# A change to a kernel

A Trainium2 kernel in Tile. Each change is traced through the code before it is run; then its result is given, and at the end why.

## The inputs

From the reference program:

~~~python
D_MODEL = 1024
BATCH = 1
SEQ = 512
DEPTH = 2
CHUNK = 64
Q_BLOCK = 128
N_A = DEPTH // 2
N_B = DEPTH - N_A
NORM_EPS = 1e-6
MLA_HEADS = D_MODEL // 128
MLA_NOPE = 128
MLA_ROPE = 64
MLA_V = 128
MLA_Q_LORA = (3 * D_MODEL) // 4
MLA_KV_LORA = D_MODEL // 2
MLA_THETA = 10000.0
MLA_GATE = MLA_HEADS * MLA_V
MLA_IN = MLA_Q_LORA + MLA_KV_LORA + MLA_ROPE + MLA_GATE
DIFF_HEADS = D_MODEL // 128
DIFF_QK = 64
DIFF_V = 2 * DIFF_QK
DIFF_ROT = DIFF_QK // 4
DIFF_THETA = 500000.0
DIFF_Q_WIDTH = DIFF_HEADS * 2 * DIFF_QK
DIFF_GATE = DIFF_HEADS * DIFF_V
DIFF_IN = DIFF_Q_WIDTH + DIFF_GATE
DIFF_KV = DIFF_HEADS * 2 * DIFF_QK + DIFF_HEADS * DIFF_V
kernel_name = "yoco_mla_diffattn_streaming_hybrid"
_drawn_inputs = setup_inputs
def setup_inputs(seed: int = 0) -> dict:
    key = jax.random.key(seed)
    ks = jax.random.split(key, 24)
    f32 = jnp.float32
    def w(k, shape, fan_in):
        return jax.random.normal(k, shape, f32) * (fan_in ** -0.5)
    def gain(k, shape):
        return 1.0 + 0.02 * jax.random.normal(k, shape, f32)
    x = jax.random.normal(ks[0], (BATCH, SEQ, D_MODEL), f32)
    start = jax.random.randint(ks[1], (BATCH, 1), 0, 4096, dtype=jnp.int32)
    positions = start + jnp.arange(SEQ, dtype=jnp.int32)[None, :]
    return {
        "x": x,
        "positions": positions,
        "a_pre_g": gain(ks[2], (N_A, D_MODEL)),
        "a_w_in": w(ks[3], (N_A, D_MODEL, MLA_IN), D_MODEL),
        "a_q_norm_g": gain(ks[4], (N_A, MLA_Q_LORA)),
        "a_w_uq": w(ks[5], (N_A, MLA_Q_LORA, MLA_HEADS * (MLA_NOPE + MLA_ROPE)), MLA_Q_LORA),
        "a_kv_norm_g": gain(ks[6], (N_A, MLA_KV_LORA)),
        "a_w_uk": w(ks[7], (N_A, MLA_KV_LORA, MLA_HEADS * MLA_NOPE), MLA_KV_LORA),
        "a_w_uv": w(ks[8], (N_A, MLA_KV_LORA, MLA_HEADS * MLA_V), MLA_KV_LORA),
        "a_w_o": w(ks[9], (N_A, MLA_HEADS * MLA_V, D_MODEL), MLA_HEADS * MLA_V),
        "a_post_g": gain(ks[10], (N_A, D_MODEL)),
        "b_kv_norm_g": gain(ks[11], (D_MODEL,)),
        "b_w_kv": w(ks[12], (D_MODEL, DIFF_KV), D_MODEL),
        "b_pre_g": gain(ks[13], (N_B, D_MODEL)),
        "b_w_in": w(ks[14], (N_B, D_MODEL, DIFF_IN), D_MODEL),
        "b_lambda": 0.1 * jax.random.normal(ks[15], (N_B, 4, DIFF_QK), f32),
        "b_subln_g": gain(ks[16], (N_B, DIFF_V)),
        "b_w_o": w(ks[17], (N_B, DIFF_HEADS * DIFF_V, D_MODEL), DIFF_HEADS * DIFF_V),
        "b_post_g": gain(ks[18], (N_B, D_MODEL)),
    }
def setup_inputs(seed=0):
    import zlib
    import numpy as np
    out = dict(_drawn_inputs(seed))
    spreads = {}
    factors = {'a_q_norm_g': 3.175,
     'a_post_g': 2.984,
     'b_kv_norm_g': 3.695,
     'b_pre_g': 3.72,
     'b_subln_g': 4.775,
     'b_post_g': 5.035}
    for name, (base, spread) in spreads.items():
        noise = np.random.default_rng([zlib.crc32(name.encode()), seed]).standard_normal(out[name].shape)
        drawn = base * np.exp(spread * noise) if base else spread * noise
        out[name] = __import__('jax').numpy.asarray(drawn.astype(out[name].dtype))
    for name, factor in factors.items():
        out[name] = (out[name] * factor).astype(out[name].dtype)
    return out
~~~

## The kernel

This version passes the check below. Parts that the changes do not touch are left out, as marked.

~~~python
import math
from contextlib import ExitStack
import numpy as np
import concourse.bacc as bacc
import concourse.bass as bass
import concourse.tile as tile
from concourse import mybir
from concourse.bass_utils import run_bass_kernel_spmd
from concourse.masks import make_identity
F32 = mybir.dt.float32
F32R = mybir.dt.float32r
I32 = mybir.dt.int32
AF = mybir.ActivationFunctionType
ALU = mybir.AluOpType
PSUM = bass.MemoryType.PSUM
DRAM = bass.MemoryType.DRAM
P = 128
S = 512
D = 1024
NT = S // P
KC = D // P
H = 8
EPS = 1e-6
NEG = -1e30
SCALE_A = (128 + 64) ** -0.5
SCALE_B = 64 ** -0.5
LAM_INIT = 0.8 - 0.6 * math.exp(-0.3 * 1)
OFF = [0, 128, 384, 768]
C_PRE, C_Q, C_KV, C_SUB = 0, 8, 14, 18
C_INV, C_SGN, C_ROT, C_REST = 19, 20, 21, 22
C_BKV, C_BPRE, NCOL = 23, 31, 39
SHUF_A = list(range(16, 32)) + list(range(16))
SHUF_B = list(range(8, 16)) + list(range(8)) + list(range(16, 32))
_TP = 2.0 * math.pi
def _short(v, bits):
    m, e = math.frexp(v)
    return math.floor(m * 2 ** bits) * 2.0 ** (e - bits)
PI1 = _short(_TP, 8)
PI2 = _short(_TP - PI1, 8)
PI3 = _short(_TP - PI1 - PI2, 8)
PI4 = _TP - PI1 - PI2 - PI3
WARM = 8
ROUND = 1.5 * 2 ** 23
def f(ap):
    return ap.bitcast(F32)
class Stream:
    def __init__(self, nc, raw, wh, wl):
        self.nc, self.rawp, self.pools = nc, raw, (wh, wl)
        self.units, self.raw, self.done = [], {}, {}
        self.n_load = self.n_split = self.n_get = 0
        self.eng = ("dve", "dve")
        self.first = {}
        self.tailed = set()
        self.cast = False
    def add(self, src, where=None, eng=None):
        self.units.append((src, where or self._tile, eng))
    def _tile(self, which, k):
        tag = ("wh", "wl")[which]
        return self.pools[which].tile([P, 1024], F32R, tag=tag, name=f"{tag}{k}")
    def load(self, upto):
        while self.n_load < min(upto, len(self.units)):
            k = self.n_load
            src = self.units[k][0]
            kc, m = src.shape[1], src.shape[2]
            t = self.first.pop(k) if k in self.first else self.rawp.tile([P, 1024], F32, tag="wr", name=f"wr{k}")
            v = t[:, :kc * m].rearrange("p (k m) -> p k m", k=kc)
            self.nc.sync.dma_start(v, src)
            self.raw[k] = v
            self.n_load += 1
    def split(self, upto):
        self.load(upto)
        while self.n_split < min(upto, len(self.units)):
            k = self.n_split
            to = [self.units[k][1](n, k) for n in range(2)]
            if to[0] is None:
                return
            raw = self.raw.pop(k)
            kc, m = raw.shape[1], raw.shape[2]
            if k in self.tailed:
                hi, lo = (t[:, None, :m + 64] for t in to)
                self.nc.vector.tensor_copy(hi[:, :, :m], raw)
                for a, o in ((0, lo[:, :, :m - 64]), (m - 64, hi[:, :, m:])):
                    v = slice(a, a + o.shape[2])
                    self.nc.vector.tensor_tensor(o, raw[:, :, v], f(hi[:, :, v]), op=ALU.subtract)
            else:
                hi, lo = (t[:, :kc * m].rearrange("p (k m) -> p k m", k=kc) for t in to)
                if self.cast:
                    self.nc.gpsimd.dma_start(hi, self.units[k][0])
                    self.nc.vector.tensor_tensor(lo, raw, f(hi), op=ALU.subtract)
                else:
                    split(self.nc, hi, lo, raw, *(self.units[k][2] or self.eng))
            self.done[k] = (hi, lo)
            self.n_split += 1
    def get(self):
        k = self.n_get
        self.split(k + 1)
        self.n_get += 1
        return self.done.pop(k)
    def ahead(self, n=2):
        self.load(self.n_get + n + 1)
        self.split(self.n_get + n)
def split(nc, hi, lo, src, eng="act", lo_eng="dve"):
    if eng == "act":
        nc.scalar.activation(hi, src, AF.Copy)
    elif eng == "pool":
        nc.gpsimd.tensor_scalar(hi, src, 1.0, 1.0, op0=ALU.mult, op1=ALU.mult)
    else:
        nc.vector.tensor_copy(hi, src)
    (nc.vector if lo_eng == "dve" else nc.gpsimd).tensor_tensor(lo, src, f(hi), op=ALU.subtract)
def body(tc, ins, outs, dbg=None):
    nc = tc.nc
    ctx = ExitStack()
    with ctx:
        _body(ctx, tc, nc, ins, outs, dbg or {})
def _body(ctx, tc, nc, ins, out, dbg):
    pool = lambda name, bufs, **k: ctx.enter_context(tc.tile_pool(name=name, bufs=bufs, **k))
# ... lines 117 to 127 left out
    drp = pool("dr", 1, space=DRAM)
    act, dve, gps, pe = nc.scalar, nc.vector, nc.gpsimd, nc.tensor
    def ps(name):
        return psp.tile([P, 512], F32, tag="ps", name=name)
    def big_t(name, dt=F32R):
        return big.tile([P, 8, 512], dt, tag="big", name=name)
    def hd_t(name, dt=F32R):
        return hd.tile([P, 512], dt, tag="hd", name=name)
    def tmp_t(name, dt=F32):
        return tmp.tile([P, 512], dt, tag="tmp", name=name)
    def tab_t(name):
        return tmp.tile([P, 512], F32, tag="tmp", name=name)
    def sm_t(name, n=4, bufs=None):
        return sm.tile([P, n], F32, tag=name, name=name, bufs=bufs)
    def dump(name, ap):
        if name in dbg:
            nc.sync.dma_start(dbg[name], ap)
    def mm3(o, w, x, first, last):
        pe.matmul(o, w[0], x[0], start=first, stop=False)
        pe.matmul(o, w[0], x[1], start=False, stop=False)
        pe.matmul(o, w[1], x[0], start=False, stop=last)
    cols = const.tile([P, NCOL], F32, name="cols")
# ... lines 150 to 153 left out
    def load_x(a, b):
        for kc in range(a, b):
            nc.sync.dma_start(xr[:, kc], ins["xT"][kc])
    def spare(which, k):
        if which:
            return epool.tile([P, 1280], F32R, tag="e", name=f"sp{k}_{which}")
        return ptp.tile([P, 1280], F32R, tag="pt", name=f"sp{k}_{which}")
    w1 = {}
    def add_wo(src):
        def second(p):
            ws.add(src[1, p], lambda which, k:
                   w1[which][:, 2 * p:2 * p + 2].rearrange("p a b -> p (a b)") if w1 else None)
        for p in range(3):
            ws.add(src[0, p])
            second(p)
        second(3)
        ws.add(src[0, 3])
    ws = Stream(nc, wrp, whp, wlp)
    ws.add(ins["w_g0"][0][:, :, :P])
    ws.add(ins["w_g0"][0][:, :, P:])
    for kc in range(1, KC):
        ws.add(ins["w_g0"][kc], spare if kc in (2, 3) else None)
    ws.tailed = set(range(1, KC + 1))
    for m in range(6):
        ws.add(ins["w_cq"][m])
    for m in range(8):
        ws.add(ins["w_za"][m])
    for n in range(2):
        for p in range(2):
            ws.add(ins["w_uv"][n, p])
    aorder = [("r", 0), ("q", 0), ("k", 0), ("k", 1), ("s", 0), ("q", 1), ("k", 2)]
    for h in range(H):
        aorder.append(("s", h + 1))
        if h + 2 < H and h % 2 == 0:
            aorder.append(("r", h + 2))
        aorder += [("q", h + 2), ("t", h), ("k", h + 3), ("p", h)] if h != 5 else [("t", h), ("q", h + 2), ("p", h)]
    aorder = [(nm, h) for nm, h in aorder if h < H]
    for nm, h in aorder:
        if nm in "rqk":
            ws.add({"r": ins["w_uqr"][h // 2], "q": ins["w_uqn"][h], "k": ins["w_uk"][h]}[nm])
    add_wo(ins["w_oa"])
    for n in range(2):
        for p in range(4):
            ws.add(ins["w_vb"][n, p], spare if n == 0 and p > 1 else None)
    border = [("k", 0), ("q", 0), ("k", 1), ("z", 0), ("s", 0), ("q", 1), ("k", 2), ("z", 1), ("z", 2), ("z", 3)]
    for h in range(H):
        border += [("s", h + 1), ("q", h + 2), ("t", h), ("k", h + 3)]
        border += [("z", z) for z in {1: [4], 3: [5], 5: [6, 7]}.get(h, [])]
        border.append(("p", h))
    border = [(nm, h) for nm, h in border if h < H]
    for nm, h in border:
        if nm in "kqz":
            ws.add(ins[f"w_{nm}b"][h], None, None if nm == "q" else ("pool", "pool"))
    add_wo(ins["w_ob"])
    wraw = big_t("wraw", F32).rearrange("p a b -> p (a b)")
    ws.first = {k: wraw[:, 576 * k - 576:576 * k] for k in range(2, 8)}
    ws.first[0], ws.first[1] = wraw[:, :P], wraw[:, P:576]
    load_x(0, 1)
    nc.sync.dma_start(cols, ins["cols"])
    ws.load(2)
    for kc in range(1, KC):
        load_x(kc, kc + 1)
        ws.load(kc + 2)
    nc.sync.dma_start(posi, bass.AP(ins["pos"].tensor, ins["pos"].offset, [[0, P], [1, S]]))
    ident = const.tile([P, P], F32, name="ident")
    make_identity(nc, ident)
    ones = const.tile([P, P], F32, name="ones")
    dve.memset(ones, 1.0)
    ones_r = const.tile([P, P], F32R, name="ones_r")
    gps.tensor_scalar(ones_r, ones, 1.0, 1.0, op0=ALU.mult, op1=ALU.mult)
    mask = const.tile([P, 512], F32, name="mask")
    gps.memset(mask, 0.0)
    gps.memset(mask[0:64, 448:512], NEG)
    ceps = const.tile([P, 2], F32, name="ceps")
    gps.memset(ceps[:, 0:1], EPS)
    gps.memset(ceps[:, 1:2], math.pi / 2)
    warm = ps("warm")
    for _ in range(WARM):
        pe.matmul(warm[:, :P], ones, ones, start=True, stop=True)
    eps_c, hpi_c = ceps[:, 0:1], ceps[:, 1:2]
    def col(c):
        return cols[:, c:c + 1]
    def rsqrt_rows(r, v2):
        act.activation(r, v2, AF.Ln, scale=2.0)
        act.activation(r, r, AF.Exp, scale=-0.5)
        t = tmp_t("nt")
        act.activation(t, r, AF.Square)
        dve.tensor_tensor(t, t, v2, op=ALU.mult)
        dve.scalar_tensor_tensor(r, t, 1.5, r, op0=ALU.subtract, op1=ALU.mult, reverse0=True)
    def rsqrt_cols(r, v2, n):
        act.activation(r, v2, AF.Ln, scale=2.0)
        act.activation(r, r, AF.Exp, scale=-0.5)
        t = sm_t(f"nt{n}", n)
        dve.tensor_tensor(t, r, r, op=ALU.mult)
        dve.tensor_tensor(t, t, v2, op=ALU.mult)
        dve.scalar_tensor_tensor(r, t, 1.5, r, op0=ALU.subtract, op1=ALU.mult, reverse0=True)
    acc_x = hd_t("acc_x", F32)
    g0 = [ps(f"g0_{m}") for m in range(5)]
    def exp_tables():
        tc.keep_in_program_order(act.preload_act_table_set("natural_log_exp_and_others"))
    def trig():
        tc.keep_in_program_order(act.preload_act_table_set("trig_and_small"))
        C, Sn, ang, n = tab_t("CA"), tab_t("SA"), tmp_t("ang"), tmp_t("n")
        posf = tmp_t("posf")
        dve.tensor_copy(posf, posi)
        dve.tensor_scalar(ang, posf, col(C_INV), None, op0=ALU.mult)
        dve.tensor_scalar(n, ang, 1.0 / _TP, ROUND, op0=ALU.mult, op1=ALU.add)
        dve.tensor_scalar(n, n, ROUND, None, op0=ALU.subtract)
        for part in (PI1, PI2, PI3, PI4):
            dve.scalar_tensor_tensor(ang, n, -part, ang, op0=ALU.mult, op1=ALU.add)
        dve.tensor_scalar(ang, ang, 3.1415925, -3.1415925, op0=ALU.min, op1=ALU.max)
        act.activation(Sn, ang, AF.Sin)
        act.activation(n, ang, AF.Abs)
        act.activation(C, n, AF.Sin, bias=hpi_c, scale=-1.0)
        dve.tensor_scalar(Sn, Sn, col(C_SGN), None, op0=ALU.mult)
        dve.tensor_scalar(C, C, col(C_ROT), col(C_REST), op0=ALU.mult, op1=ALU.add)
        other = []
        for t, name in ((C, "CB"), (Sn, "SB")):
            b = tab_t(name)
            for a in (0, 64):
                act.dma_start(b[a:a + 64], t[64:128])
            act.dma_start(t[64:128], t[0:64])
            other.append(b)
        return C, Sn, *other
    for kc in range(KC):
        for c in first if kc == 0 else [slice(0, 512)]:
            behind = act.activation(xh[:, kc, c], xr[:, kc, c], AF.Copy, scale=col(C_PRE + kc))
        dve.scalar_tensor_tensor(xl[:, kc], xr[:, kc], col(C_PRE + kc), f(xh[:, kc]),
                                 op0=ALU.mult, op1=ALU.subtract)
        g = [ws.get()]
        if kc == 0:
            g.append(ws.get())
        ws.ahead(3 if kc == 0 else 2)
        sq = acc_x if kc == 0 else hd_t("sqx", F32)
        with tc.issue_after(behind.ins):
            act.activation(sq, xr[:, kc], AF.Square)
        if kc:
            gps.tensor_tensor(acc_x, acc_x, sq, op=ALU.add)
        for m in range(5):
            gh, gl = g[1 if kc == 0 and m else 0]
            k = m - 1 if kc == 0 and m else m
            ms = slice(k * P, k * P + P)
            if kc == 0 and m == 0:
                for c in first:
                    pe.matmul(g0[m][:, c], gh[:, 0, ms], xh[:, kc, c], start=c is first[0], stop=False)
                pe.matmul(g0[m], gl[:, 0, ms], xh[:, kc], start=False, stop=False)
                pe.matmul(g0[m], gh[:, 0, ms], xl[:, kc], start=False, stop=False)
                continue
            if m == 4:
                for part in (xh, xl):
                    pe.matmul(g0[m], gh[:, 0, ms], part[:, kc], start=kc == 0 and part is xh, stop=kc == 7 and part is xl)
                continue
            mm3(g0[m], (gh[:, 0, ms], gl[:, 0, ms]), (xh[:, kc], xl[:, kc]), kc == 0, kc == 7)
    ws.cast = True
    def rope(src, C, Sn, shuf):
        a, b = tmp_t("ra"), tmp_t("rb")
        dve.stream_shuffle(b, src, shuf)
        dve.tensor_tensor(a, src, C, op=ALU.mult)
        gps.tensor_tensor(b, b, Sn, op=ALU.mult)
        dve.tensor_tensor(a, a, b, op=ALU.add)
        return a
# ... lines 315 to 321 left out
        wh, wl = ws.get()
        o = ps(f"cq{m}")
        for kc in range(KC):
            mm3(o, (wh[:, kc], wl[:, kc]), (xh[:, kc], xl[:, kc]), kc == 0, kc == KC - 1)
        act.activation(cqh[:, m], o, AF.Copy, scale=col(C_Q + m))
        sq = acc_q if m == 0 else tmp_t("sq")
# ... lines 328 to 337 left out
        sq = acc_kv if m == 0 else hd_t("sqkv", F32)
# ... lines 339 to 348 left out
    pe.matmul(ssx, ones_r, axh, start=True, stop=False)
    pe.matmul(ssx, ones_r, axl, start=False, stop=True)
# ... lines 351 to 356 left out
    pe.matmul(sskv, ones_r, akh, start=True, stop=False)
    pe.matmul(sskv, ones_r, akl, start=False, stop=True)
# ... lines 359 to 368 left out
    zg = big_t("za", F32)
    def za(m):
        wh, wl = ws.get()
        o = ps(f"za{m}")
        for kc in range(KC):
            mm3(o, (wh[:, kc], wl[:, kc]), (xh[:, kc], xl[:, kc]), kc == 0, kc == KC - 1)
        dve.tensor_tensor(zg[:, m], o, rx, op=ALU.mult)
        ws.ahead()
# ... lines 377 to 386 left out
    CA, SA, CB, SB = trig()
# ... lines 388 to 408 left out
    stacks = {}
    qk = {}
    def proj_a(nm, h):
        n, (xa, xb) = (4, (cnh, cnl)) if nm == "k" else (6, (cqh, cql))
        wh, wl = ws.get()
        o = ps(f"{nm}a{h}")
        for kc in range(n):
            mm3(o, (wh[:, kc], wl[:, kc]), (xa[:, kc], xb[:, kc]), kc == 0, kc == n - 1)
        if nm == "r":
            r = rope(o, CA, SA, SHUF_A)
            for g in range(2):
                st = hd_t(f"qs{h + g}")
                hi, lo = st[64 * g:64 * g + 64], st[64 - 64 * g:128 - 64 * g]
                rr = r[64 * g:64 * g + 64]
                act.activation(hi, rr, AF.Copy)
                dve.tensor_tensor(lo, rr, f(hi), op=ALU.subtract)
                stacks[h + g] = st
        else:
            hi, lo = hd_t(f"{nm}nh{h}"), hd_t(f"{nm}nl{h}")
            split(nc, hi, lo, o)
            qk[nm, h] = (hi, lo)
        ws.ahead()
    def softmax_part(h, tags, srcs, nscale):
        e = [epool.tile([P, 1280], F32, tag="e", name=f"e{tag}{h}") for tag in tags]
        st = [[sm_t(n + tag) for n in ("mx", "l", "ri")] for tag in tags]
        for i in range(NT):
            n = P * (i + 1)
            one = slice(i, i + 1)
            for et, (mx, l, _), src in zip(e, st, srcs):
                ev = et[:, OFF[i]:OFF[i] + n]
                o = src(i)
                last = dve.tensor_tensor_reduce(
                    out=ev, in0=o[:, :n], in1=mask[:, 512 - n:], op0=ALU.add, op1=ALU.min, scalar=-3 * NEG,
                    scale=nscale if isinstance(nscale, float) else nscale[:, one], accum_out=mx[:, one])
                act.activation(ev, ev, AF.Exp, bias=mx[:, one], scale=-1.0, accum_out=l[:, one])
        behind[h] = last.ins
        for _, l, ri in st:
            dve.reciprocal(ri, l)
        return [(et, x[2]) for et, x in zip(e, st)]
    behind = {}
    es = {}
    def scores_a(h):
        (qh, ql), (kh, kl) = qk.pop(("q", h)), qk.pop(("k", h))
        st = stacks.pop(h)
        def src(i):
            n = P * (i + 1)
            ti = slice(i * P, i * P + P)
            o = ps(f"sa{h}_{i}")
            mm3(o[:, :n], (qh[:, ti], ql[:, ti]), (kh[:, :n], kl[:, :n]), True, False)
            pe.matmul(o[:, :n], st[:, ti], krh[:, :n], start=False, stop=False)
            pe.matmul(o[:, :n], st[:, ti], krl[:, :n], start=False, stop=True)
            return o
        (e, ri), = softmax_part(h, "a", [src], nsB)
        for i in range(NT):
            ev = e[:, OFF[i]:OFF[i] + P * (i + 1)]
            gps.tensor_scalar(ev, ev, ri[:, i:i + 1], 1.0, op0=ALU.mult, op1=ALU.mult)
        es[h] = e
    PT = [(0, 0), (512, 1), (1024, 2), (896, 3)]
    def transposes(h):
        e = es.pop(h)
        b = [ps(f"pt{h}_{k}") for k in range(3)]
        where = [(b[0], 0), (b[1], 0), (b[2], 0), (b[1], 384)]
        for i in range(NT):
            for j in range(i + 1):
                t, o = where[j]
                pe.transpose(t[:, o + (i - j) * P:o + (i - j) * P + P],
                             e[:, OFF[i] + j * P:OFF[i] + j * P + P], ident)
        ph = ptp.tile([P, 1280], F32R, tag="pt", name=f"pth{h}")
        pl = ptp.tile([P, 1280], F32R, tag="pt", name=f"ptl{h}")
        for k, (o, n) in enumerate(((0, 512), (512, 512), (1024, 256))):
            split(nc, ph[:, o:o + n], pl[:, o:o + n], b[k][:, :n])
        return ph, pl
    def pv(h, p):
        o = ps(f"o{h}")
        hs = slice((h % 4) * P, (h % 4) * P + P)
        for j in range(NT):
            n = 512 - P * j
            off = PT[j][0]
            rhs = (p[0][:, off:off + n], p[1][:, off:off + n])
            v = (vh[:, 2 * j + h // 4, hs], vl[:, 2 * j + h // 4, hs])
            mm3(o[:, P * j:], v, rhs, j == 0, j == NT - 1)
        return o
    def gate_a(h, o):
        dve.tensor_tensor(zg[:, h], o, zg[:, h], op=ALU.mult)
    def split_og(zg, ogh, ogl, hs):
        for h in hs:
            split(nc, ogh[:, h], ogl[:, h], zg[:, h])
    def wo_half0(w, h, tiles):
        ogh, ogl = st["og"]
        for i in tiles:
            ti = slice(i * P, i * P + P)
            mm3(st["acc"][i], (ogh[:, h, ti], ogl[:, h, ti]), (w[0][:, h % 2], w[1][:, h % 2]), h == 0, h == H - 1)
    def wo_half1(o, i, w1, ogh, ogl, hs, c=slice(0, 512)):
        ti = slice(i * P, i * P + P)
        for h in hs:
            mm3(o[:, :c.stop - c.start], (ogh[:, h, ti], ogl[:, h, ti]), (w1[0][:, h, c], w1[1][:, h, c]), h == 0, h == H - 1)
    def rows(src, name, new=lambda n: hd_t(n, F32)):
        t = [new(name + "0"), new(name + "1")]
        for n in range(2):
            nc.sync.dma_start(t[n], src[n])
        return t
    def bcast_row(src, name):
        return rows([bass.AP(src.tensor, src.offset + 512 * n, [[0, P], [1, 512]]) for n in range(2)], name, tab_t)
    half_mean = math.sqrt(0.5 / D)
    def inv_norm(r, halves, junk):
        ss, v2 = sm_t("ss", 3), sm_t("v2", 1)
        for n, o in enumerate(halves):
            act.activation(junk[n], o, AF.Square, scale=half_mean, accum_out=ss[:, n:n + 1])
        for n in range(2, len(halves)):
            dve.tensor_tensor(ss[:, 0:1], ss[:, 0:1], ss[:, n - 1:n], op=ALU.add)
        n = len(halves) - 1
        dve.scalar_tensor_tensor(v2, ss[:, 0:1], 0.5 * EPS, ss[:, n:n + 1], op0=ALU.add, op1=ALU.add)
        rsqrt_cols(r, v2, 1)
    v3 = lambda a: a.rearrange("p (k t) -> p k t", k=4)
    def j3(a, like):
        return v3(a) if len(like.shape) == 3 else a[:, :like.shape[1]]
    def post(parts, done=None):
        r = sm_t("r", 1)
        inv_norm(r, [o for o, _, _, _ in parts], [j3(tmp_t("sq"), o) for o, _, _, _ in parts])
        for o, g, _, t in parts:
            dve.tensor_tensor(t, o, g, op=ALU.mult)
        for n, (_, _, res, t) in enumerate(parts):
            dve.scalar_tensor_tensor(res, t, r, res, op0=ALU.mult, op1=ALU.add)
            if done:
                done(n)
    st = {}
    def wo_pair(q):
        w = ws.get()
        for h in (2 * q, 2 * q + 1):
            wo_half0(w, h, range(NT))
        ws.ahead()
        for _ in range(2 if q == 2 else 1):
            ws.get()
            ws.ahead()
    pe_order = lambda: tc.manual_schedule(engines={mybir.EngineType.PE})
    def wo_end(norm, done, cut=False):
        w = ws.get()
        wo_tile(0, range(2))
        norm(6)
        split_og(zg, *st["og"], [6])
        wo_tile(0, range(2, 5))
        norm(7)
        split_og(zg, *st["og"], [7])
        wo_tile(0, range(5, 7))
        wo_half0(w, 6, range(NT))
        for i in range(NT):
            wo_half0(w, 7, [i])
            if cut and i == NT - 1:
                st["o1", i] = [ps(f"wo1_{i}_{k}")[:, :256] for k in range(2)]
                for o, c in zip(st["o1", i], LAST):
                    wo_half1(o, i, st["w1"], *st["og"], range(H), c)
            else:
                wo_tile(i, range(H) if i else [7])
            if i == 0:
                ws.ahead()
            done(i)
    LAST = [slice(0, 256), slice(256, 512)]
    def wo_tile(i, hs):
        if hs[0] == 0:
            st["o1", i] = ps(f"wo1_{i}")
        wo_half1(st["o1", i], i, st["w1"], *st["og"], hs)
    def attention(order, zg, proj, scores, norm, after):
        pt = {}
        for nm, h in order:
            if nm == "s":
                scores(h)
            elif nm == "t":
                if h == 6:
                    st["og"] = big_t("ogh"), big_t("ogl")
                    with tc.issue_after(behind[6]):
                        split_og(zg, *st["og"], range(5))
                    w1[0], w1[1] = st["w1"] = big_t("w1h"), big_t("w1l")
                    st["acc"] = [ps(f"wo0_{i}") for i in range(NT)]
                    wo_pair(0)
                pt[h] = transposes(h)
                if h == 6:
                    norm(5)
                    split_og(zg, *st["og"], [5])
                    wo_pair(1)
                if h == 7:
                    wo_pair(2)
            elif nm == "p":
                if 0 < h < 6:
                    norm(h - 1)
                after(h, pv(h, pt.pop(h)))
            else:
                proj(nm, h)
    attention(aorder, zg, proj_a, scores_a, lambda h: None, gate_a)
    hT1h, hT1l, hTf = big_t("hT1h"), big_t("hT1l"), big_t("hTf", F32)
    hdr = drp.tile([NT, 2, P, 512], F32, name="hdr")
    hrows = {}
    def chain_a(i, o1):
        res = xrows[i]
        ts = [hTf[:, 4 * n:4 * n + 4, i * P:i * P + P] for n in range(2)]
        post([(v3(o), v3(g), v3(x), t) for o, g, x, t in zip((st["acc"][i], o1), g_a, res, ts)])
        r = sm_t("rh", 1)
        inv_norm(r, [v3(a) for a in res], ts)
        for n in range(2):
            gps.dma_start(hdr[i, n], res[n])
            gps.tensor_scalar(ts[n], v3(res[n]), r, 1.0, op0=ALU.mult, op1=ALU.mult)
        hrows[i] = ts
    gkv_b = cols[:, C_BKV:C_BKV + 8]
    hps = {}
    def trans_h(i):
        hh = hrows.pop(i)
        hps[i] = [ps(f"hT{i}_{n}") for n in range(2)]
        for n, o in enumerate(hps[i]):
            for j in range(4):
                pe.transpose(o[:, j * P:j * P + P], hh[n][:, j], ident)
    def evac_h(i):
        ti = slice(i * P, i * P + P)
        for n, o in enumerate(hps.pop(i)):
            ov = o.rearrange("p (k t) -> p k t", k=4)
            ks = slice(4 * n, 4 * n + 4)
            act.activation(hTf[:, ks, ti], ov, AF.Copy)
            t = tmp_t("hg").rearrange("p (k t) -> p k t", k=4)
            dve.tensor_tensor(t, ov, gkv_b[:, ks].unsqueeze(2).to_broadcast([P, 4, P]), op=ALU.mult)
            split(nc, hT1h[:, ks, ti], hT1l[:, ks, ti], t)
    vb = {}
    def v_evac(i, n, o):
        split(nc, vb["h"][:, 2 * i + n], vb["l"][:, 2 * i + n], o)
    def vb_half0():
# ... lines 631 to 643 left out
    def done_a(i):
        if i == 0:
            w1.clear()
        if i > 1:
            trans_h(i - 2)
        chain_a(i, st["o1", i])
        if i > 1:
            evac_h(i - 2)
        wv.append(ws.get())
        if i < 2:
            ws.ahead()
    g_a = bcast_row(ins["a_post_g"], "ga")
    xrows = [rows([ins["x"][i, n] for n in range(2)], f"xr{i}") for i in range(NT)]
    with pe_order():
        wo_end(lambda h: None, done_a)
        vb_half0()
    vh, vl = vb["h"], vb["l"]
    hT2h, hT2l = big_t("hT2h"), big_t("hT2l")
    lam = tmp_t("lam")[:, :256].rearrange("p (a b) -> p a b", a=4)
    act.dma_start(lam, bass.AP(ins["lam"].tensor, ins["lam"].offset, [[0, P], [64, 4], [1, 64]]))
    lt, ls = tmp_t("lt"), sm_t("ls", 4, 1)
    for k in range(2):
        dve.tensor_tensor(lt[:, 64 * k:64 * k + 64], lam[:, 2 * k], lam[:, 2 * k + 1], op=ALU.mult)
        dve.tensor_reduce(ls[:, k:k + 1], lt[:, 64 * k:64 * k + 64], op=ALU.add, axis=mybir.AxisListType.X)
    act.activation(ls[:, 0:2], ls[:, 0:2], AF.Exp)
    dve.tensor_tensor(ls[:, 2:3], ls[:, 0:1], ls[:, 1:2], op=ALU.subtract)
    dve.tensor_scalar(ls[:, 2:3], ls[:, 2:3], LAM_INIT, None, op0=ALU.add)
    lam_c = ls[:, 2:3]
    dve.tensor_scalar(ls[:, 3:4], col(C_SUB), 1.0 - LAM_INIT, None, op0=ALU.mult)
    gsub = ls[:, 3:4]
    o = [ps(f"vb1_{i}") for i in range(NT)]
    for p in range(4):
        wh, wl = ws.get()
        for kc in (2 * p, 2 * p + 1):
            act.activation(hT2h[:, kc], hTf[:, kc], AF.Copy, scale=col(C_BPRE + kc))
            dve.scalar_tensor_tensor(hT2l[:, kc], hTf[:, kc], col(C_BPRE + kc), f(hT2h[:, kc]),
                                     op0=ALU.mult, op1=ALU.subtract)
        for i in range(NT):
            ti = slice(i * P, i * P + P)
            for j in range(2):
                kc = 2 * p + j
                mm3(o[i], (hT1h[:, kc, ti], hT1l[:, kc, ti]), (wh[:, j], wl[:, j]), kc == 0, kc == KC - 1)
        ws.ahead()
    for i in range(NT):
        v_evac(i, 1, o[i])
    zg = big_t("zb", F32)
    qkb = {}
    def big_proj(h, nm, act_in):
        wh, wl = ws.get()
        o = ps(f"{nm}b{h}")
        for kc in range(KC):
            mm3(o, (wh[:, kc], wl[:, kc]), (act_in[0][:, kc], act_in[1][:, kc]), kc == 0, kc == KC - 1)
        return o
    def proj_b(nm, h):
        act_in = (hT1h, hT1l) if nm == "k" else (hT2h, hT2l)
        r = rope(big_proj(h, nm, act_in), CB, SB, SHUF_B)
        both = [hd_t(f"{nm}{g}") for g in range(2)]
        low = hd_t(f"{nm}l") if nm == "k" else None
        for g, t in enumerate(both):
            own, other = (slice(64 * n, 64 * n + 64) for n in (g, 1 - g))
            act.activation(t[own], r[own], AF.Copy)
            if nm == "q":
                dve.tensor_tensor(t[other], r[own], f(t[own]), op=ALU.subtract)
            else:
                act.activation(t[other], r[own], AF.Copy)
                dve.tensor_tensor(low[own], r[own], f(t[own]), op=ALU.subtract)
        qkb[nm, h] = (both, low)
        ws.ahead()
    def proj_z(h):
        o = big_proj(h, "z", (hT2h, hT2l))
        act.activation(zg[:, h], o, AF.Copy)
        ws.ahead()
    def silu(a, b):
        act.activation(zg[:, a:b], zg[:, a:b], AF.Silu)
        exp_tables()
    def proj_of(nm, h):
        if nm != "z":
            return proj_b(nm, h)
        proj_z(h)
        if h == 3:
            silu(0, 4)
    def scores_b(h):
        (kb, kl), (qb, _) = qkb.pop(("k", h)), qkb.pop(("q", h))
        second = {}
        def src(i):
            n = P * (i + 1)
            ti = slice(i * P, i * P + P)
            os = [ps(f"sb{h}_{g}_{i}") for g in range(2)]
            for g in range(2):
                pe.matmul(os[g][:, :n], qb[g][:, ti], kb[g][:, :n], start=True, stop=False)
            for g in range(2):
                rs = slice(64 * g, 64 * g + 64)
                pe.matmul(os[g][:, :n], qb[g][rs, ti], kl[rs, :n], start=False, stop=True)
            second[i] = os[1]
            return os[0]
        (e1, r1), (e2, r2) = softmax_part(h, "bc", [src, second.get], -SCALE_B)
        dve.tensor_scalar(r2, r2, lam_c, None, op0=ALU.mult)
        for i in range(NT):
            w = slice(OFF[i], OFF[i] + P * (i + 1))
            gps.tensor_scalar(e2[:, w], e2[:, w], r2[:, i:i + 1], 1.0, op0=ALU.mult, op1=ALU.mult)
            dve.scalar_tensor_tensor(e1[:, w], e1[:, w], r1[:, i:i + 1], e2[:, w],
                                     op0=ALU.mult, op1=ALU.subtract)
        es[h] = e1
    ob = {}
    def subln_sq(h, o):
        sq = tmp_t("sqo")
        if h < H - 1:
            s2 = tmp_t("sqo2")
            act.activation(sq[0:64], o[0:64], AF.Square)
            act.activation(s2[0:64], o[64:128], AF.Square)
            dve.tensor_tensor(sq[0:64], sq[0:64], s2[0:64], op=ALU.add)
            ob[h] = tmp_t("sqs", F32R)
            act.activation(ob[h][0:64], sq[0:64], AF.Copy)
            dve.tensor_tensor(ob[h][64:128], sq[0:64], f(ob[h][0:64]), op=ALU.subtract)
        else:
            act.activation(sq, o, AF.Square)
            ob[h] = sq
        dve.scalar_tensor_tensor(zg[:, h], o, gsub, zg[:, h], op0=ALU.mult, op1=ALU.mult)
    def subln(h):
        b = ps(f"ssb{h}")
        pe.matmul(b, ones_r if h < H - 1 else ones, ob.pop(h), start=True, stop=True)
        rs = tmp_t("rs")
        act.activation(rs, b, AF.Ln, bias=eps_c, scale=1.0 / 128)
        act.activation(rs, rs, AF.Exp, scale=-0.5)
        (dve if h > 4 else gps).tensor_tensor(zg[:, h], zg[:, h], rs, op=ALU.mult)
    def after_b(h, o):
        subln_sq(h, o)
        if h in (3, 5):
            silu(h + 1, h + 3)
    attention(border, zg, proj_of, scores_b, subln, after_b)
    def done_b(i):
        if i == NT - 1:
            o = [(0, slice(0, 512), st["acc"][i])] + [(1, c, t) for c, t in zip(LAST, st["o1", i])]
        else:
            o = [(n, slice(0, 512), t) for n, t in enumerate((st["acc"][i], st["o1", i]))]
        og = tmp_t("og0"), tmp_t("og1")
        def store(k):
            n, c, _ = o[k]
            nc.sync.dma_start(out[i, n][:, c], hb[i][n][:, c])
        post([(t, g_b[n][:, c], hb[i][n][:, c], og[n][:, c]) for n, c, t in o], store)
    g_b = bcast_row(ins["b_post_g"], "gb")
    hb = [rows([hdr[i, n] for n in range(2)], f"hr{i}") for i in range(NT)]
    with pe_order():
        wo_end(subln, done_b, True)
_PERM = np.concatenate([np.arange(0, 16), np.arange(32, 48), np.arange(16, 32), np.arange(48, 64)])
def _mt(w):
    k, n = w.shape
    return w.reshape(k // P, P, n // P, P).transpose(2, 1, 0, 3)
def _half(w):
    k = w.shape[0]
    return w.reshape(k // 256, 2, P, 2, 512).transpose(3, 0, 2, 1, 4)
def arrange(inputs):
    a = {k: np.asarray(v) for k, v in inputs.items()}
    x = a["x"][0]
    win, uq, wkv, binw = a["a_w_in"][0], a["a_w_uq"][0], a["b_w_kv"], a["b_w_in"][0]
    kr = win[:, 1280:1344][:, _PERM]
    g0 = np.concatenate([win[:, 768:1280], kr], axis=1)
    uq = uq.reshape(768, H, 192)
    d = {}
    d["xT"] = x.T.reshape(KC, P, S)
    d["x"] = x.reshape(NT, P, 2, 512).transpose(0, 2, 1, 3)
    d["pos"] = a["positions"].reshape(S)
    d["w_g0"] = g0.reshape(KC, P, 1, 576)
    d["w_cq"] = _mt(win[:, :768])
    d["w_za"] = _mt(win[:, 1344:])
    d["w_uqn"] = _mt(uq[:, :, :128].reshape(768, 1024))
    d["w_uqr"] = _mt(uq[:, :, 128:][:, :, _PERM].reshape(768, 512))
    d["w_uk"] = _mt(a["a_w_uk"][0])
    d["w_uv"] = _half(a["a_w_uv"][0])
    d["w_oa"] = _half(a["a_w_o"][0])
    d["w_kb"] = _mt(wkv[:, :1024])
    d["w_vb"] = _half(wkv[:, 1024:])
    d["w_qb"] = _mt(binw[:, :1024])
    d["w_zb"] = _mt(binw[:, 1024:])
    d["w_ob"] = _half(a["b_w_o"][0])
    d["a_post_g"] = a["a_post_g"][0]
    d["b_post_g"] = a["b_post_g"][0]
    d["lam"] = a["b_lambda"][0]
    r = np.arange(P)
    inva = (10000.0 ** (-np.arange(0, 64, 2, dtype=np.float64) / 64)).astype(np.float32)
    invb = (500000.0 ** (-np.arange(0, 16, 2, dtype=np.float64) / 16)).astype(np.float32)
    rot = (r % 64) < 16
    cols = np.zeros((P, NCOL), np.float32)
    for c, g in ((C_PRE, a["a_pre_g"][0]), (C_Q, a["a_q_norm_g"][0]), (C_KV, a["a_kv_norm_g"][0]),
                 (C_SUB, a["b_subln_g"][0]), (C_BKV, a["b_kv_norm_g"]), (C_BPRE, a["b_pre_g"][0])):
        g = g.reshape(-1, P).T
        cols[:, c:c + g.shape[1]] = g
    a_rows = r < 64
    cols[:, C_INV] = np.where(a_rows, inva[((r // 32) % 2) * 16 + r % 16], np.where(rot, invb[r % 8], 0.0))
    cols[:, C_SGN] = np.where(a_rows, np.where(r % 32 < 16, -1.0, 1.0),
                              np.where(rot, np.where(r % 16 < 8, -1.0, 1.0), 0.0))
    cols[:, C_ROT] = a_rows | rot
    cols[:, C_REST] = ~(a_rows | rot)
    d["cols"] = cols
    return {k: np.ascontiguousarray(v) for k, v in d.items()}
def build(nc, d, dbg=None):
    ins = {k: nc.dram_tensor(f"in_{k}", v.shape, mybir.dt.from_np(v.dtype), kind="ExternalInput").ap()
           for k, v in d.items()}
    out = nc.dram_tensor("out", (NT, 2, P, 512), F32, kind="ExternalOutput").ap()
    dd = {k: nc.dram_tensor("dbg_" + k, s, F32, kind="ExternalOutput").ap() for k, s in (dbg or {}).items()}
    with tile.TileContext(nc, schedule_with_timeline_sim=True) as tc:
        body(tc, ins, out, dd)
def kernel(**inputs):
    d = arrange(inputs)
    nc = bacc.Bacc("TRN2", target_bir_lowering=False, num_devices=1)
    build(nc, d)
    r = run_bass_kernel_spmd(nc, [{f"in_{k}": v for k, v in d.items()}], core_ids=[0])
    o = np.asarray(r.results[0]["out"]).reshape(NT, 2, P, 512)
    return np.ascontiguousarray(o.transpose(0, 2, 1, 3)).reshape(1, S, D)
~~~

## The check

Each version is built for the chip and then run in the instruction-level simulator with its race detector on. The run must end, and the outputs must be finite and agree with the reference within bounds. A version can fail by a data race, a semaphore race, a deadlock, NaN or inf, wrong values, a read of memory that it has not written, or a refusal by the build. The simulator fills memory that was never written with NaN and refuses most reads of bytes that still belong to an earlier tile. Tile gives a tile its slot at its first write; tiles of one tag take their slots in the order in which the code first writes them, while other ready work may be reordered; a deadlock over slots is found when the kernel is built.

## Change 1, to the kernel above

~~~diff
--- before.py
+++ after.py
@@ -27,10 +27,9 @@
 LAM_INIT = 0.8 - 0.6 * math.exp(-0.3 * 1)
 OFF = [0, 128, 384, 768]
 C_PRE, C_Q, C_KV, C_SUB = 0, 8, 14, 18
-C_INV, C_SGN, C_ROT, C_REST = 19, 20, 21, 22
-C_BKV, C_BPRE, NCOL = 23, 31, 39
+C_INV, C_SGN = 19, 20
+C_BKV, C_BPRE, NCOL = 21, 29, 37
 SHUF_A = list(range(16, 32)) + list(range(16))
-SHUF_B = list(range(8, 16)) + list(range(8)) + list(range(16, 32))
 _TP = 2.0 * math.pi
 def _short(v, bits):
     m, e = math.frexp(v)
@@ -195,15 +194,11 @@
     for n in range(2):
         for p in range(4):
             ws.add(ins["w_vb"][n, p], spare if n == 0 and p > 1 else None)
-    border = [("k", 0), ("q", 0), ("k", 1), ("z", 0), ("s", 0), ("q", 1), ("k", 2), ("z", 1), ("z", 2), ("z", 3)]
-    for h in range(H):
-        border += [("s", h + 1), ("q", h + 2), ("t", h), ("k", h + 3)]
-        border += [("z", z) for z in {1: [4], 3: [5], 5: [6, 7]}.get(h, [])]
-        border.append(("p", h))
-    border = [(nm, h) for nm, h in border if h < H]
-    for nm, h in border:
-        if nm in "kqz":
-            ws.add(ins[f"w_{nm}b"][h], None, None if nm == "q" else ("pool", "pool"))
+    dense = [("k", m) for m in range(5)] + [("q", m) for m in range(5)]
+    beside = ([("z", m) for m in range(4)] + [("k", m) for m in range(5, 8)] + [("q", m) for m in range(5, 8)]
+              + [("z", m) for m in range(4, 8)])
+    for nm, m in dense + beside:
+        ws.add(ins[f"w_{nm}b"][m])
     add_wo(ins["w_ob"])
     wraw = big_t("wraw", F32).rearrange("p a b -> p (a b)")
     ws.first = {k: wraw[:, 576 * k - 576:576 * k] for k in range(2, 8)}
@@ -266,7 +261,6 @@
         act.activation(n, ang, AF.Abs)
         act.activation(C, n, AF.Sin, bias=hpi_c, scale=-1.0)
         dve.tensor_scalar(Sn, Sn, col(C_SGN), None, op0=ALU.mult)
-        dve.tensor_scalar(C, C, col(C_ROT), col(C_REST), op0=ALU.mult, op1=ALU.add)
         other = []
         for t, name in ((C, "CB"), (Sn, "SB")):
             b = tab_t(name)
@@ -288,7 +282,7 @@
         with tc.issue_after(behind.ins):
             act.activation(sq, xr[:, kc], AF.Square)
         if kc:
-            gps.tensor_tensor(acc_x, acc_x, sq, op=ALU.add)
+            dve.tensor_tensor(acc_x, acc_x, sq, op=ALU.add)
         for m in range(5):
             gh, gl = g[1 if kc == 0 and m else 0]
             k = m - 1 if kc == 0 and m else m
@@ -428,7 +422,7 @@
             split(nc, hi, lo, o)
             qk[nm, h] = (hi, lo)
         ws.ahead()
-    def softmax_part(h, tags, srcs, nscale):
+    def softmax_part(h, tags, srcs, nscale, gap=None):
         e = [epool.tile([P, 1280], F32, tag="e", name=f"e{tag}{h}") for tag in tags]
         st = [[sm_t(n + tag) for n in ("mx", "l", "ri")] for tag in tags]
         for i in range(NT):
@@ -441,6 +435,8 @@
                     out=ev, in0=o[:, :n], in1=mask[:, 512 - n:], op0=ALU.add, op1=ALU.min, scalar=-3 * NEG,
                     scale=nscale if isinstance(nscale, float) else nscale[:, one], accum_out=mx[:, one])
                 act.activation(ev, ev, AF.Exp, bias=mx[:, one], scale=-1.0, accum_out=l[:, one])
+            if gap and i == 1:
+                gap()
         behind[h] = last.ins
         for _, l, ri in st:
             dve.reciprocal(ri, l)
@@ -671,106 +667,153 @@
     lam_c = ls[:, 2:3]
     dve.tensor_scalar(ls[:, 3:4], col(C_SUB), 1.0 - LAM_INIT, None, op0=ALU.mult)
     gsub = ls[:, 3:4]
-    o = [ps(f"vb1_{i}") for i in range(NT)]
-    for p in range(4):
-        wh, wl = ws.get()
-        for kc in (2 * p, 2 * p + 1):
-            act.activation(hT2h[:, kc], hTf[:, kc], AF.Copy, scale=col(C_BPRE + kc))
-            dve.scalar_tensor_tensor(hT2l[:, kc], hTf[:, kc], col(C_BPRE + kc), f(hT2h[:, kc]),
-                                     op0=ALU.mult, op1=ALU.subtract)
+    def vb_half1():
+        o = [ps(f"vb1_{i}") for i in range(NT)]
+        for p in range(4):
+            wh, wl = ws.get()
+            for kc in (2 * p, 2 * p + 1):
+                act.activation(hT2h[:, kc], hTf[:, kc], AF.Copy, scale=col(C_BPRE + kc))
+                dve.scalar_tensor_tensor(hT2l[:, kc], hTf[:, kc], col(C_BPRE + kc), f(hT2h[:, kc]),
+                                         op0=ALU.mult, op1=ALU.subtract)
+            for i in range(NT):
+                ti = slice(i * P, i * P + P)
+                for j in range(2):
+                    kc = 2 * p + j
+                    mm3(o[i], (hT1h[:, kc, ti], hT1l[:, kc, ti]), (wh[:, j], wl[:, j]), kc == 0, kc == KC - 1)
+            ws.ahead()
         for i in range(NT):
-            ti = slice(i * P, i * P + P)
-            for j in range(2):
-                kc = 2 * p + j
-                mm3(o[i], (hT1h[:, kc, ti], hT1l[:, kc, ti]), (wh[:, j], wl[:, j]), kc == 0, kc == KC - 1)
-        ws.ahead()
-    for i in range(NT):
-        v_evac(i, 1, o[i])
+            v_evac(i, 1, o[i])
     zg = big_t("zb", F32)
-    qkb = {}
-    def big_proj(h, nm, act_in):
-        wh, wl = ws.get()
-        o = ps(f"{nm}b{h}")
-        for kc in range(KC):
-            mm3(o, (wh[:, kc], wl[:, kc]), (act_in[0][:, kc], act_in[1][:, kc]), kc == 0, kc == KC - 1)
-        return o
-    def proj_b(nm, h):
-        act_in = (hT1h, hT1l) if nm == "k" else (hT2h, hT2l)
-        r = rope(big_proj(h, nm, act_in), CB, SB, SHUF_B)
-        both = [hd_t(f"{nm}{g}") for g in range(2)]
-        low = hd_t(f"{nm}l") if nm == "k" else None
-        for g, t in enumerate(both):
-            own, other = (slice(64 * n, 64 * n + 64) for n in (g, 1 - g))
-            act.activation(t[own], r[own], AF.Copy)
-            if nm == "q":
-                dve.tensor_tensor(t[other], r[own], f(t[own]), op=ALU.subtract)
-            else:
-                act.activation(t[other], r[own], AF.Copy)
-                dve.tensor_tensor(low[own], r[own], f(t[own]), op=ALU.subtract)
-        qkb[nm, h] = (both, low)
-        ws.ahead()
-    def proj_z(h):
-        o = big_proj(h, "z", (hT2h, hT2l))
-        act.activation(zg[:, h], o, AF.Copy)
-        ws.ahead()
+    rotated = {}
+    scratch = {nm: drp.tile([2 * H, 2, 64, 512], F32, name=f"{nm}dr") for nm in "qk"}
+    def to_scratch(nm, hs, rs, src):
+        parts = hd_t(f"{nm}sh"), hd_t(f"{nm}sl")
+        split(nc, *parts, src)
+        for n, t in enumerate(parts):
+            nc.sync.dma_start(scratch[nm][hs, n, rs], f(t[:]))
+    def rotate(nm, x1, x2):
+        for n, (c, s, op) in enumerate(((x1, x2, ALU.subtract), (x2, x1, ALU.add))):
+            a, b = tmp_t("ra"), tmp_t("rb")
+            dve.tensor_tensor(a, c, CB, op=ALU.mult)
+            dve.tensor_tensor(b, s, SB, op=ALU.mult)
+            dve.tensor_tensor(a, a, b, op=op)
+            to_scratch(nm, slice(0, 2 * H), slice(8 * n, 8 * n + 8), a)
     def silu(a, b):
         act.activation(zg[:, a:b], zg[:, a:b], AF.Silu)
         exp_tables()
-    def proj_of(nm, h):
-        if nm != "z":
-            return proj_b(nm, h)
-        proj_z(h)
-        if h == 3:
-            silu(0, 4)
-    def scores_b(h):
-        (kb, kl), (qb, _) = qkb.pop(("k", h)), qkb.pop(("q", h))
+    def evac(nm, m, o):
+        if nm == "z":
+            act.activation(zg[:, m], o, AF.Copy)
+            if m in (3, 5, 7):
+                silu({3: 0, 5: 4, 7: 6}[m], m + 1)
+        elif m == 0:
+            rotated[nm] = o
+        elif m == 1:
+            rotate(nm, rotated.pop(nm), o)
+        else:
+            g, t = divmod(m - 2, 3)
+            to_scratch(nm, slice(8 * g, 8 * g + 8), slice(16 + 16 * t, 32 + 16 * t), o)
+    def unit(nm, m):
+        x = (hT1h, hT1l) if nm == "k" else (hT2h, hT2l)
+        w = ws.get()
+        o = ps(f"{nm}b{m}")
+        for kc in range(KC):
+            if kc == KC // 2:
+                yield
+            mm3(o, (w[0][:, kc], w[1][:, kc]), (x[0][:, kc], x[1][:, kc]), kc == 0, kc == KC - 1)
+        ws.ahead()
+        evac(nm, m, o)
+        yield
+    halves = (None for nm, m in beside for _ in unit(nm, m))
+    def fill(n):
+        for _ in range(n):
+            next(halves)
+    heads = {}
+    def load_head(h):
+        for g in range(2):
+            q, kh, kl = (hd_t(f"{n}{g}") for n in ("q", "kh", "kl"))
+            nc.sync.dma_start(f(q[:]), scratch["q"][2 * h + g].rearrange("n r t -> (n r) t"))
+            for n, t in enumerate((kh, kl)):
+                nc.sync.dma_start(f(t[:]), scratch["k"][2 * h + g, n].unsqueeze(0).to_broadcast([2, 64, 512]))
+            heads[h, g] = q, kh, kl
+    def scores_b(h, gap):
+        hg = [heads.pop((h, g)) for g in range(2)]
         second = {}
         def src(i):
             n = P * (i + 1)
             ti = slice(i * P, i * P + P)
             os = [ps(f"sb{h}_{g}_{i}") for g in range(2)]
-            for g in range(2):
-                pe.matmul(os[g][:, :n], qb[g][:, ti], kb[g][:, :n], start=True, stop=False)
-            for g in range(2):
-                rs = slice(64 * g, 64 * g + 64)
-                pe.matmul(os[g][:, :n], qb[g][rs, ti], kl[rs, :n], start=False, stop=True)
+            for o, (q, kh, kl) in zip(os, hg):
+                pe.matmul(o[:, :n], q[:, ti], kh[:, :n], start=True, stop=False)
+                pe.matmul(o[:, :n], q[:, ti], kl[:, :n], start=False, stop=True)
             second[i] = os[1]
             return os[0]
-        (e1, r1), (e2, r2) = softmax_part(h, "bc", [src, second.get], -SCALE_B)
+        (e1, r1), (e2, r2) = softmax_part(h, "bc", [src, second.get], -SCALE_B, gap)
+        if h + 1 < H:
+            load_head(h + 1)
         dve.tensor_scalar(r2, r2, lam_c, None, op0=ALU.mult)
         for i in range(NT):
             w = slice(OFF[i], OFF[i] + P * (i + 1))
-            gps.tensor_scalar(e2[:, w], e2[:, w], r2[:, i:i + 1], 1.0, op0=ALU.mult, op1=ALU.mult)
+            act.activation(e2[:, w], e2[:, w], AF.Copy, scale=r2[:, i:i + 1])
             dve.scalar_tensor_tensor(e1[:, w], e1[:, w], r1[:, i:i + 1], e2[:, w],
                                      op0=ALU.mult, op1=ALU.subtract)
         es[h] = e1
     ob = {}
     def subln_sq(h, o):
         sq = tmp_t("sqo")
+        act.activation(sq, o, AF.Square)
         if h < H - 1:
-            s2 = tmp_t("sqo2")
-            act.activation(sq[0:64], o[0:64], AF.Square)
-            act.activation(s2[0:64], o[64:128], AF.Square)
-            dve.tensor_tensor(sq[0:64], sq[0:64], s2[0:64], op=ALU.add)
-            ob[h] = tmp_t("sqs", F32R)
-            act.activation(ob[h][0:64], sq[0:64], AF.Copy)
-            dve.tensor_tensor(ob[h][64:128], sq[0:64], f(ob[h][0:64]), op=ALU.subtract)
+            ob[h] = tmp_t("sqh", F32R), tmp_t("sql", F32R)
+            split(nc, *ob[h], sq)
         else:
-            act.activation(sq, o, AF.Square)
-            ob[h] = sq
+            ob[h] = sq,
         dve.scalar_tensor_tensor(zg[:, h], o, gsub, zg[:, h], op0=ALU.mult, op1=ALU.mult)
     def subln(h):
         b = ps(f"ssb{h}")
-        pe.matmul(b, ones_r if h < H - 1 else ones, ob.pop(h), start=True, stop=True)
+        parts = ob.pop(h)
+        for n, t in enumerate(parts):
+            pe.matmul(b, ones_r if len(parts) > 1 else ones, t, start=n == 0, stop=n == len(parts) - 1)
         rs = tmp_t("rs")
         act.activation(rs, b, AF.Ln, bias=eps_c, scale=1.0 / 128)
         act.activation(rs, rs, AF.Exp, scale=-0.5)
         (dve if h > 4 else gps).tensor_tensor(zg[:, h], zg[:, h], rs, op=ALU.mult)
-    def after_b(h, o):
-        subln_sq(h, o)
-        if h in (3, 5):
-            silu(h + 1, h + 3)
-    attention(border, zg, proj_of, scores_b, subln, after_b)
+    BESIDE = [(1, 1, 2), (1, 2, 2), (1, 2, 1), (1, 0, 1), (1, 1, 1), (1, 0, 1), (0, 0, 0)]
+    def attention_b():
+        pt = {}
+        fill(4)
+        scores_b(0, lambda: fill(1))
+        fill(3)
+        for h in range(H):
+            a, b, c = BESIDE[h] if h + 1 < H else (0, 0, 0)
+            if h + 1 < H:
+                scores_b(h + 1, lambda: fill(a))
+                fill(b)
+            if h == 2:
+                st["og"] = big_t("ogh"), big_t("ogl")
+            if h == 6:
+                w1[0], w1[1] = st["w1"] = big_t("w1h"), big_t("w1l")
+                st["acc"] = [ps(f"wo0_{i}") for i in range(NT)]
+                wo_pair(0)
+            pt[h] = transposes(h)
+            fill(c)
+            if h == 6:
+                subln(5)
+                split_og(zg, *st["og"], [5])
+                wo_pair(1)
+            elif h == 7:
+                wo_pair(2)
+            elif h:
+                subln(h - 1)
+                if h > 1:
+                    split_og(zg, *st["og"], [h - 1] if h > 2 else [0, 1])
+            subln_sq(h, pv(h, pt.pop(h)))
+    with pe_order():
+        vb_half1()
+        for nm, m in dense:
+            for _ in unit(nm, m):
+                pass
+        load_head(0)
+        attention_b()
     def done_b(i):
         if i == NT - 1:
             o = [(0, slice(0, 512), st["acc"][i])] + [(1, c, t) for c, t in zip(LAST, st["o1", i])]
@@ -786,6 +829,11 @@
     with pe_order():
         wo_end(subln, done_b, True)
 _PERM = np.concatenate([np.arange(0, 16), np.arange(32, 48), np.arange(16, 32), np.arange(48, 64)])
+_HALF = 64 * np.arange(2 * H)
+_ROWS_B = np.concatenate(
+    [(_HALF[:, None] + np.arange(8 * n, 8 * n + 8)).ravel() for n in range(2)]
+    + [(_HALF[8 * g:8 * g + 8, None] + np.arange(16 + 16 * t, 32 + 16 * t)).ravel()
+       for g in range(2) for t in range(3)])
 def _mt(w):
     k, n = w.shape
     return w.reshape(k // P, P, n // P, P).transpose(2, 1, 0, 3)
@@ -811,9 +859,9 @@
     d["w_uk"] = _mt(a["a_w_uk"][0])
     d["w_uv"] = _half(a["a_w_uv"][0])
     d["w_oa"] = _half(a["a_w_o"][0])
-    d["w_kb"] = _mt(wkv[:, :1024])
+    d["w_kb"] = _mt(wkv[:, :1024][:, _ROWS_B])
     d["w_vb"] = _half(wkv[:, 1024:])
-    d["w_qb"] = _mt(binw[:, :1024])
+    d["w_qb"] = _mt(binw[:, :1024][:, _ROWS_B])
     d["w_zb"] = _mt(binw[:, 1024:])
     d["w_ob"] = _half(a["b_w_o"][0])
     d["a_post_g"] = a["a_post_g"][0]
@@ -822,18 +870,14 @@
     r = np.arange(P)
     inva = (10000.0 ** (-np.arange(0, 64, 2, dtype=np.float64) / 64)).astype(np.float32)
     invb = (500000.0 ** (-np.arange(0, 16, 2, dtype=np.float64) / 16)).astype(np.float32)
-    rot = (r % 64) < 16
     cols = np.zeros((P, NCOL), np.float32)
     for c, g in ((C_PRE, a["a_pre_g"][0]), (C_Q, a["a_q_norm_g"][0]), (C_KV, a["a_kv_norm_g"][0]),
                  (C_SUB, a["b_subln_g"][0]), (C_BKV, a["b_kv_norm_g"]), (C_BPRE, a["b_pre_g"][0])):
         g = g.reshape(-1, P).T
         cols[:, c:c + g.shape[1]] = g
     a_rows = r < 64
-    cols[:, C_INV] = np.where(a_rows, inva[((r // 32) % 2) * 16 + r % 16], np.where(rot, invb[r % 8], 0.0))
-    cols[:, C_SGN] = np.where(a_rows, np.where(r % 32 < 16, -1.0, 1.0),
-                              np.where(rot, np.where(r % 16 < 8, -1.0, 1.0), 0.0))
-    cols[:, C_ROT] = a_rows | rot
-    cols[:, C_REST] = ~(a_rows | rot)
+    cols[:, C_INV] = np.where(a_rows, inva[((r // 32) % 2) * 16 + r % 16], invb[r % 8])
+    cols[:, C_SGN] = np.where(a_rows & (r % 32 < 16), -1.0, 1.0)
     d["cols"] = cols
     return {k: np.ascontiguousarray(v) for k, v in d.items()}
 def build(nc, d, dbg=None):
~~~

### Trace

1. The hunks, in order.
- Constants: C_ROT, C_REST and SHUF_B go; C_BKV=21, C_BPRE=29, NCOL=37.
- Stream queue: `border` is replaced by `dense + beside`; the pool splits go.
- `trig`: the ROT/REST line on C is removed.
- `acc_x` add moves from Pool to Vector.
- `softmax_part` gains `gap`, called once after i=1.
- Block B: `vb_half1` becomes a function. DRAM tiles `kdr`/`qdr` of [16,2,64,512] appear, with `to_scratch`, `rotate`, `evac`, `unit`, `fill`, `load_head`, `scores_b` and `attention_b`. Tags used are hd, tmp, ps, big.
- Host: `_ROWS_B` permutes w_kb and w_qb; INV and SGN rows change.

2. Columns. C_PRE 0–7, C_Q 8–13, C_KV 14–17, C_SUB 18, INV 19, SGN 20, BKV 21–28, BPRE 29–36: 37 columns with no overlap. `gkv_b = cols[:, C_BKV:C_BKV + 8]` stays in range.

3. Do the tables still give the right rotation? Rows 64–127 now hold `invb[r % 8]` with sign 1, and `b[a:a + 64], t[64:128]` duplicates them to 128 rows. Block 0 of `_ROWS_B` has row 8*half + j holding dim j, block 1 dim 8+j. Frequency r%8 = j matches. `rotate` yields x1·c − x2·s and x2·c + x1·s, as the old shuffle and signs did. For rows 0–63, ROT was 1 and REST 0, so removing the line leaves CA alone.

4. Row permutation. 128 + 128 + 6·128 = 1024 columns. For m=2..7, `g, t = divmod(m - 2, 3)` gives (0,0),(0,1),(0,2),(1,0),(1,1),(1,2), the same order as `for g in range(2) for t in range(3)`. Row 16·half+i carries dim 16+16t+i, and the destination `slice(16 + 16 * t, 32 + 16 * t)` for halves 8g..8g+7 agrees. Thus m=2,3,4 fill heads 0–3 and m=5,6,7 fill heads 4–7.

5. Stream order. `ws.get()` takes units in queue order: k0–4, q0–4, then z0–3, k5–7, q5–7, z4–7. `attention_b` draws `halves` from the same `beside`, so weights match names. Total fills: 4+1+3=8, then BESIDE sums 4+5+4+2+3+2=20, in all 28 = 14 units·2. All units are drawn before h=6 takes `wo_pair(0)`, so the w_ob units come next as queued.

6. Operands. `act.activation(e2..., scale=r2[:, i:i + 1])` is a per-partition scale in SBUF, which the ScalarE page of the Trainium skill allows. In `rotate`, `c` or `s` is one PSUM operand beside an SBUF table, so each Vector instruction has at most one PSUM input. The add of `acc_x` on Vector has legal SBUF inputs. In `to_scratch` the SBUF side has 128 partitions in dim 0 and the DRAM side [16,8,512] or [8,16,512], equal element counts. The k load broadcasts a source by step 0, which the DMA page permits for sources. The Trainium skill does not say how the builder compares differently split shapes.

7. Score arithmetic. q holds hi on rows 0–63 and lo on 64–127 (`"n r t -> (n r) t"`); kh repeats k's hi on both halves. q·kh gives (qh+ql)·kh and q·kl gives (qh+ql)·kl. Both sit in one accumulation group with start and stop set, so the group arithmetic is sound.

8. PSUM in the dense part: `rotated[nm] = o` holds one ps slot until m=1 evacuates it. The m=1 unit follows directly, so the hold is short.

9. Who writes scratch before `load_head` reads it? Head 0 is loaded after all of `dense`, so m=0..4 of both k and q are traced: rows 0–15 of all halves and rows 16–63 of halves 0–7. `load_head(1)`, `load_head(2)` and `load_head(3)` stay in halves 2–7, written. `load_head(4)` reads halves 8 and 9, whose rows 16–63 need k5,k6,k7 and q5,q6,q7.

10. Where is `load_head(4)` called? At the end of softmax in `scores_b(3)`: `if h + 1 < H: load_head(h + 1)`, reached from loop trip h=2 by `scores_b(h + 1, lambda: fill(a))`. The half count by then:
- `fill(4)`, gap `fill(1)`, `fill(3)`: 8, z0–z3 complete.
- h=0, (1,1,2): 12, k5 and k6 complete.
- h=1, (1,2,2): 17, k7 at 14, q5 at 16, first half of q6 at 17.
- h=2, gap a=1 inside `scores_b(3)`: 18, q6 complete.
The `fill(b)` of 2 that would finish q7 comes after `scores_b` returns.

11. Does one half step finish more than that? `unit` yields once at kc=4 and once after `evac`. Eighteen `next` calls finish nine units: four z, three k, q5 and q6. Could the gap run twice? `if gap and i == 1` runs once per head. So `evac("q", 7, o)`, writing `scratch["q"][8:16, n, 48:64]`, is traced at half 20, after `load_head(4)`.

12. What does the load then get? `scratch["q"][2 * h + g]` with h=4 spans rows 0–63 of both parts of halves 8 and 9. Rows 48–63 have no earlier writer: `drp.tile` only allocates, and q2..q4 write halves 0–7. Tile derives dependencies from trace order, so the later q7 store becomes a write after the read, ordered behind it. No schedule can put the bytes there first. The read is of bytes in a new DRAM tile, which the simulator fills with NaN. These rows become partitions 48–63 and 112–127 of `q`.

13. Consequence: `pe.matmul(o[:, :n], q[:, ti], kh...)` sums over those partitions, so every score of head 4 is NaN, and it passes into Exp and the output. k is complete at that moment (14 halves), so only q is at fault. For heads 5–7 the calls come at 21 or more halves, after q7.

14. Remaining places. zg: z0–3 are evacuated and `silu(0, 4)` traced before `subln_sq(0)`; z4,z5 end at half 24, within trip h=3 (21+2=23) and h=4's first fill (24), before `subln_sq(4)`. z6,z7 end at 28 in trip h=5, before `subln_sq(6)`. The split of og covers [0,1] at h=2, then 2, 3, 4, and [5] at h=6: heads 0–5, with 6 and 7 in `wo_end`. The hd bufs line is left out, so slot pressure cannot be totalled; load tiles of one head are read by PE matmuls earlier in program order than the next head's loads.

15. Weighing: the q load for head 4 precedes the store of its last sixteen dims on every schedule. The unwritten DRAM bytes are NaN and flow into the scores. The likely forecast is NaN on the way, with a report of the unwritten read itself as the alternative label; a build refusal over the split DMA shapes is a smaller possibility.

Verdict before the run: it produces NaN or inf (chance of passing: 5 in 100).

### Result

The version produced NaN or inf.

~~~text
NonfiniteError: qdr_2922 has 16384 nan elements, 25%
~~~

## Trying a fix

Steps 9 to 12 found it: for q, `load_head(4)` comes at half 18, `evac("q", 7, o)` at half 20. `qdr`'s 16384 NaN are 2·16·512, 25% of one slice's 2·64·512. The load must follow `fill(b)`; moving the calls keeps the `BESIDE` counts.

~~~diff
--- before.py
+++ after.py
@@ -750,6 +750,4 @@
             return os[0]
         (e1, r1), (e2, r2) = softmax_part(h, "bc", [src, second.get], -SCALE_B, gap)
-        if h + 1 < H:
-            load_head(h + 1)
         dve.tensor_scalar(r2, r2, lam_c, None, op0=ALU.mult)
         for i in range(NT):
@@ -784,4 +782,5 @@
         scores_b(0, lambda: fill(1))
         fill(3)
+        load_head(1)
         for h in range(H):
             a, b, c = BESIDE[h] if h + 1 < H else (0, 0, 0)
@@ -789,4 +788,6 @@
                 scores_b(h + 1, lambda: fill(a))
                 fill(b)
+                if h + 2 < H:
+                    load_head(h + 2)
             if h == 2:
                 st["og"] = big_t("ogh"), big_t("ogl")
~~~

`load_head(4)` now comes after 20 halves, so q7's stores precede it and Tile makes the load wait. Heads 5 to 7 load later still; heads 1 to 3 need only dense rows. The six load tiles follow the fill's `hd` tiles and still precede the next head's scores, while the PE order is unchanged. A slot deadlock over the unprinted `hd` count, or a value fault hidden behind the NaN, remains a small risk. Chance of passing: 85 in 100.

The patched version passed the check.

The pass confirms that head 4's load, traced behind `fill(b)`, now reads written rows. The patch cures the fault by placing the read after its last writer. It gives up the earlier place of the reloads, ahead of `fill(b)`. Larger counts in `BESIDE` before the old call, with the total kept at 28, would be another place to mend, untried here. The patched version was not run on a chip.

## Why change 1 failed

The rule comes from the code: a read of `scratch["q"]` has to be traced after the `to_scratch` that writes those rows, because Tile derives its waits from trace order. Before the change there was no such reload: `proj_b` put each head's q and k into `hd` tiles under `qkb[nm, h]`, and `scores_b` popped them, so a head used too early would have been a missing key.

A run on a chip would be harmed: by the code the store comes after the load, so head 4 would use whatever the DRAM held. That was not run.

The trace in hindsight. Steps 10 to 12 decided it, and their count holds. Step 13's path through scores and Exp was not needed: the message names the DRAM tile, so the report precedes the matmul. Step 6's open doubt about differently split DMA shapes is settled for the build, since the run got as far as the load and the patched version keeps those lines. Step 14's slot doubt rested on left-out pool lines. A deadlock over slots is found when the kernel is built, and the failing version was built and ran, so it is settled for that order; the patched version's pass settles it for its own.

To carry over. When generator-driven work is interleaved with DRAM scratch reloads, count the steps drawn at each reload and check that the last writer of every row it reads has already been traced. In this case the tight point is the first head of the second group.
